# A change to a kernel

A Trainium2 kernel in Tile. Each change is traced through the code before it is run; then its result is given, and at the end why.

## The inputs

From the reference program:

~~~python
D_MODEL = 2048
BATCH = 1
SEQ = 256
DEPTH = 1
GDN_HEADS = 8
GDN_DK = D_MODEL // 16
GDN_DV = D_MODEL // GDN_HEADS
GDN_QK = GDN_HEADS * GDN_DK
GDN_V = GDN_HEADS * GDN_DV
CONV_WIDTH = 4
RET_HEADS = 8
RET_DK = D_MODEL // 16
RET_DV = D_MODEL // RET_HEADS
RET_QK = RET_HEADS * RET_DK
RET_V = RET_HEADS * RET_DV
ROPE_BASE = 10000.0
CHUNK = 64
D_FF = ((8 * D_MODEL // 3 + 255) // 256) * 256
EPS = 1e-6
IN_SPLITS = (2 * GDN_QK + GDN_V, GDN_V, GDN_HEADS, GDN_HEADS,
             RET_QK, RET_QK, RET_V, RET_V, D_MODEL, D_MODEL)
N_IN = sum(IN_SPLITS)
kernel_name = "hybrid_gdn_retention_gated_merge"
_drawn_inputs = setup_inputs
def setup_inputs(seed: int = 0) -> dict:
    key = jax.random.key(seed)
    ks = jax.random.split(key, 16)
    f32 = jnp.float32
    x = jax.random.normal(ks[0], (BATCH, SEQ, D_MODEL), f32)
    norm1_w = 1.0 + 0.02 * jax.random.normal(ks[1], (DEPTH, D_MODEL), f32)
    w_in = jax.random.normal(ks[2], (DEPTH, D_MODEL, N_IN), f32) * D_MODEL ** -0.5
    conv_w = jax.random.normal(ks[3], (DEPTH, CONV_WIDTH, 2 * GDN_QK + GDN_V), f32) * CONV_WIDTH ** -0.5
    a_log = jnp.log(jax.random.uniform(ks[4], (DEPTH, GDN_HEADS), f32, 1.0, 16.0))
    dt = jnp.exp(jax.random.uniform(ks[5], (DEPTH, GDN_HEADS), f32, float(np.log(1e-3)), float(np.log(1e-1))))
    dt_bias = dt + jnp.log(-jnp.expm1(-dt))
    gdn_norm_w = 1.0 + 0.02 * jax.random.normal(ks[6], (DEPTH, GDN_DV), f32)
    ret_norm_w = 1.0 + 0.02 * jax.random.normal(ks[7], (DEPTH, RET_V), f32)
    w_out = jax.random.normal(ks[8], (DEPTH, D_MODEL, D_MODEL), f32) * D_MODEL ** -0.5
    norm2_w = 1.0 + 0.02 * jax.random.normal(ks[9], (DEPTH, D_MODEL), f32)
    w_gate = jax.random.normal(ks[10], (DEPTH, D_MODEL, D_FF), f32) * D_MODEL ** -0.5
    w_up = jax.random.normal(ks[11], (DEPTH, D_MODEL, D_FF), f32) * D_MODEL ** -0.5
    w_down = jax.random.normal(ks[12], (DEPTH, D_FF, D_MODEL), f32) * D_FF ** -0.5
    norm_f_w = 1.0 + 0.02 * jax.random.normal(ks[13], (D_MODEL,), f32)
    return {"x": x, "norm1_w": norm1_w, "w_in": w_in, "conv_w": conv_w, "a_log": a_log,
            "dt_bias": dt_bias, "gdn_norm_w": gdn_norm_w, "ret_norm_w": ret_norm_w,
            "w_out": w_out, "norm2_w": norm2_w, "w_gate": w_gate, "w_up": w_up,
            "w_down": w_down, "norm_f_w": norm_f_w}
def setup_inputs(seed=0):
    import zlib
    import numpy as np
    out = dict(_drawn_inputs(seed))
    spreads = {}
    factors = {'norm1_w': 3.097,
     'gdn_norm_w': 26.863,
     'ret_norm_w': 26.787,
     'norm2_w': 12.971,
     'norm_f_w': 7.703}
    for name, (base, spread) in spreads.items():
        noise = np.random.default_rng([zlib.crc32(name.encode()), seed]).standard_normal(out[name].shape)
        drawn = base * np.exp(spread * noise) if base else spread * noise
        out[name] = __import__('jax').numpy.asarray(drawn.astype(out[name].dtype))
    for name, factor in factors.items():
        out[name] = (out[name] * factor).astype(out[name].dtype)
    return out
~~~

## The kernel

This version passes the check below. Parts that the changes do not touch are left out, as marked.

~~~python
from contextlib import ExitStack
import concourse.bass as bass
import concourse.tile as tile
from concourse import mybir
from concourse._compat import with_exitstack
F32 = mybir.dt.float32
F32R = mybir.dt.float32r
AF = mybir.ActivationFunctionType
ALU = mybir.AluOpType
P = 128
D = 2048
KT = D // P
S = 256
NC = S // P
EPS = 1e-6
# ... lines 16 to 18 left out
NWARM = 10
HOLD, SUMS_AT = 2, 14
EARLY = 28
Q2 = 2
SQ = 4
W_AT0, W_AT, W_TR0, W_TR = 6, 1, 5, 1
PAUSE_M, PAUSE_P = 2, 2
SP_BEFORE, SP_AFTER = 2, 1
SBLK = [(), (2, 3), (2, 3), (3,)]
SPOS = [(), ((7, 7), (16, 8)), ((6, 9), (15, 9)), ((10, 14),)]
SIDE = [(b, i) for b in range(NBLK) for i in SBLK[b]]
# ... lines 30 to 41 stand in the diff
C_MK = C_IC + 32
C_COS = C_MK + 5 * 32
C_SIN = C_COS + S
C_END = C_SIN + S
@with_exitstack
def kernel_body(
    ctx: ExitStack, tc: tile.TileContext,
    xT, wab, wqk, wtm, wsm, wout, wgate, wup, wst, wdown,
    w1, w2, wf, convw, alog, dtb, gnw, rnw, cst, dmat, out,
):
    nc = tc.nc
    V, A_, PE, G = nc.vector, nc.scalar, nc.tensor, nc.gpsimd
    PSUM = bass.MemoryType.PSUM
    con = ctx.enter_context(tc.tile_pool(name="con", bufs=1))
    wts = ctx.enter_context(tc.tile_pool(name="wts", bufs=2))
    act = ctx.enter_context(tc.tile_pool(name="act", bufs=1))
    pp = ctx.enter_context(tc.tile_pool(name="pp", bufs=2, space=PSUM))
    mx = ctx.enter_context(tc.tile_pool(name="mx", bufs=2, space=PSUM))
    sp = ctx.enter_context(tc.tile_pool(name="sp", bufs=4, space=PSUM))
    turns_of = {"unit": 0, "mix": 0}
    sp_free = []
    def ps_sums(name):
        return sp.tile([P, 512], F32, tag="sp", name=name)
# ... lines 65 to 70 left out
    def ps_mix(name):
        if first[0] and unit[0] < EARLY:
            return ps_turn("mix", [("mx", mx), ("pp", pp)], name)
        return ps_turn("mix", [("mx", mx), ("sp", sp)] if sums_away() else [("mx", mx)], name)
    def ps_unit(name):
# ... lines 76 to 80 left out
    def find_free():
        pair = [u[1] == PAIR for u in units]
        sp_free[:] = [not any(pair[max(0, i - SP_AFTER):i + SP_BEFORE]) for i in range(len(units))]
        busy = [i for i, p in enumerate(pair) if p]
        for i in busy:
            if i + 1 < len(units) and any(pair[i + 1:i + 8]):
                for k in range(i, i + 8):
                    sp_free[min(k, len(units) - 1)] = False
    units = []
    loaded = []
    events = {}
    done = [0]
# ... lines 93 to 95 left out
    def wtile(tag, name, dt=F32R):
        bufs = WBUFS[tag]
        if tag in more:
            pool, n = more[tag]
            n[0] += 1
            if n[0] % (bufs + 1) == 0:
                return pool.tile([P, 2048], dt, tag=tag, name=f"{tag}_{name}")
        return wts.tile([P, 2048], dt, tag=tag, name=f"{tag}_{name}", bufs=bufs)
    fetched = []
    def fetch_next(pieces=1):
        i = len(fetched)
        src, n, name, _ = units[i]
        raw = wtile("raw", name, F32)
        fetched.append(raw)
        if n == PAIR:
            fetch_pair(src, raw)
# ... lines 112 to 118 stand in the diff
    split_ins = {}
    def split_part(i, r):
        _, n, name, _ = units[i]
        if len(parts) == i:
            parts.append((wtile("hi", name), wtile("lo", name)))
        hi, lo = parts[i]
        w = fetched[i][:, 256:2048] if n == PAIR else fetched[i]
        ia = A_.activation(hi[:, r], w[:, r], AF.Copy)
        iv = V.tensor_tensor(out=lo[:, r], in0=w[:, r], in1=hi[:, r].bitcast(F32), op=ALU.subtract)
        split_ins[i] = ia.ins, iv.ins
    def load_next(pieces=1):
# ... lines 130 to 132 left out
        if len(parts) == i:
            split_part(i, slice(0, 1792 if units[i][1] == PAIR else units[i][1]))
        loaded.append(parts[i])
    def fetch_pair(src, raw):
        rv = raw.rearrange("p (s n) -> p s n", s=8)
        nc.sync.dma_start(raw[:, 0:1024], src)
        V.tensor_tensor(out=rv[:, 4:6], in0=rv[:, 0:1].to_broadcast([P, 2, 256]), in1=rv[:, 1:3], op=ALU.subtract)
        V.tensor_tensor(out=rv[:, 6], in0=rv[:, 2], in1=rv[:, 4], op=ALU.subtract)
        V.tensor_tensor(out=rv[:, 7], in0=rv[:, 3], in1=rv[:, 6], op=ALU.subtract)
    def after(n, fn):
        events.setdefault(done[0] + n, []).append(fn)
    def chain(gen):
        def step():
            try:
                next(gen)
            except StopIteration:
                return
            after(1, step)
        step()
    def run_units(upto=None):
        while unit[0] < (len(units) if upto is None else upto):
            i = unit[0]
            ahead = i + 1 + (AHEAD if first[0] else AHEAD2)
            while len(fetched) < min(len(units), ahead + FETCH):
                fetch_next()
            while len(loaded) < min(len(units), ahead):
                load_next()
            hi, lo = loaded[i]
            loaded[i] = fetched[i] = parts[i] = None
            unit[0] += 1
            done[0] += 1 if units[i][1] != PAIR or not first[0] else 0
            units[i][3](hi, lo)
            for fn in events.pop(done[0], []):
                fn()
    def flush():
        while events:
            done[0] += 1
            for fn in events.pop(done[0], []):
                fn()
    def feature_major(src, nk, ah, al, name, evac):
        o = []
        def begin():
            o.append(ps_unit(f"ps_{name}")[:, :S])
        def products(hi, lo, k0, k1):
            for k in range(k0, k1):
                PE.matmul(o[0], hi[:, k * P:(k + 1) * P], ah[:, k, :], start=(k == 0), stop=False)
                PE.matmul(o[0], hi[:, k * P:(k + 1) * P], al[:, k, :], start=False, stop=False)
            for k in range(k0, k1):
                PE.matmul(o[0], lo[:, k * P:(k + 1) * P], ah[:, k, :], start=False, stop=(k == nk - 1))
        def compute(hi, lo):
            begin()
            g = nk if unit[0] != 3 or not first[0] else nk // Q2
            for k in range(0, nk, g):
                products(hi, lo, k, k + g)
            evac(o[0])
        compute.steps = begin, products, lambda: evac(o[0])
        units.append((src, nk * P, name, compute))
    def start_pair(before):
        c = [units[i][3].steps for i in range(2)]
        for i in range(2):
            fetched.append(wtile("raw", units[i][2], F32))
            parts.append((wtile("hi", units[i][2]), wtile("lo", units[i][2])))
            loaded.append(parts[i])
        for q in range(4):
            before(q)
            r = slice(512 * q, 512 * q + 512)
            for i in range(2):
                nc.sync.dma_start(fetched[i][:, r], units[i][0][:, r])
                split_part(i, r)
        def both(*_):
            for begin, _, _ in c:
# ... lines 204 to 207 left out
            for _, _, end in c:
                end()
        w = parts[:2]
        units[0] = units[0][:3] + (lambda hi, lo: None,)
        units[1] = units[1][:3] + (both,)
    def token_major(src, uh, ul, name, evac, bank):
        pst = []
        def part(kg):
            def compute(hi, lo):
                if kg == 0:
                    pst.extend(bank(f"ps_{name}_{c}") for c in range(NC))
                for c in range(NC):
                    for j in range(4):
                        k = kg * 4 + j
                        w = hi[:, j * 512:(j + 1) * 512]
                        PE.matmul(pst[c], uh[:, k, c * P:(c + 1) * P], w, start=(k == 0), stop=False)
                        PE.matmul(pst[c], ul[:, k, c * P:(c + 1) * P], w, start=False, stop=False)
                for c in range(NC):
                    for j in range(4):
                        k = kg * 4 + j
                        PE.matmul(pst[c], uh[:, k, c * P:(c + 1) * P], lo[:, j * 512:(j + 1) * 512],
                                  start=False, stop=(k == KT - 1))
                if kg == 3:
                    evac(pst)
# ... lines 232 to 237 stand in the diff
        def lhs(h):
            def a(j, k, c):
                return (ah if h else al)[:, 2 * j + k, c * P:(c + 1) * P]
            def m(j, i):
                return (sh if h else sl)[:, j, i]
            return (
                (lambda j: a(j, 0, 0), 0, 2, 0),
                (lambda j: a(j, 1, 0), 2, 0, 0),
                (lambda j: a(j, 1, 1), 6, 1, 0),
                (lambda j: m(j, 0), 3, 3, 0),
                (lambda j: m(j, 1), 5, 0, 1),
# ... lines 249 to 251 left out
        def part(j):
            def compute(hi, lo):
                if j == 0:
                    T.extend(ps_sums(f"pst_{name}_{i}") for i in range(4))
                for w, h in ((hi, True), (hi, False), (lo, True)):
                    for op, slot, bank, half in lhs(h):
                        PE.matmul(T[bank][:, half * S:(half + 1) * S], op(j), w[:, slot * 256:(slot + 1) * 256],
                                  start=(j == 0 and w is hi and h and half == 0),
                                  stop=(j == KT // 2 - 1 and w is lo), skip_group_check=True)
                if j == KT // 2 - 1:
                    if before:
                        before()
                    finish()
            return compute
        def two(t):
            return t.rearrange("p (a b) -> p a b", a=2)
        def finish():
            Z, s1 = zt(name)
            A_.activation(s1, T[2][:, 0:S], AF.Copy)
            V.tensor_tensor(out=Z[:, 0:2], in0=two(T[0]), in1=s1.unsqueeze(1).to_broadcast([P, 2, S]), op=ALU.add)
            V.tensor_tensor(out=Z[:, 2], in0=T[2][:, S:], in1=Z[:, 1], op=ALU.add)
            V.tensor_tensor(out=Z[:, 3:5], in0=T[3][:, 0:S].unsqueeze(1).to_broadcast([P, 2, S]), in1=Z[:, 1:3],
                            op=ALU.add)
            V.tensor_tensor(out=Z[:, 2:4], in0=two(T[1]), in1=Z[:, 2:4], op=ALU.add)
            then((Z[:, 0:4:3], Z[:, 2:5:2]))
        return [(src[j], PAIR, f"{name}_{j}", part(j)) for j in range(KT // 2)]
    def token_sums(hw, sm, shq, slq):
        A = hw.rearrange("p (a b) t -> p a b t", a=2)
        a11, a21, a12, a22 = A[:, :, 0, 0:P], A[:, :, 0, P:S], A[:, :, 1, 0:P], A[:, :, 1, P:S]
        V.tensor_tensor(out=sm[:, :, 0], in0=a21, in1=a22, op=ALU.add)
        V.tensor_tensor(out=sm[:, :, 2], in0=a21, in1=a11, op=ALU.subtract)
        V.tensor_tensor(out=sm[:, :, 1], in0=sm[:, :, 0], in1=a11, op=ALU.subtract)
        V.tensor_tensor(out=sm[:, :, 3], in0=a12, in1=sm[:, :, 1], op=ALU.subtract)
        def fl4(t):
            return t.rearrange("p a b t -> p (a b t)")
        A_.activation(fl4(shq), fl4(sm), AF.Copy)
        V.tensor_tensor(out=fl4(slq), in0=fl4(sm), in1=fl4(shq).bitcast(F32), op=ALU.subtract)
    def spread(main, other, lead=1, tail=0):
        out, k = [], 0
        span = max(len(main) - lead - tail, 1)
        for i, u in enumerate(main):
            out.append(u)
            upto = min(len(other), max(0, (i + 1 - lead) * len(other) // span)) if i + 1 > lead else 0
            while k < upto:
                out.append(other[k])
                k += 1
        return out + other[k:]
    w1s = con.tile([P, KT], F32, name="w1s")
    cs = con.tile([P, C_END], F32, name="cs")
    ident = cs[:, C_ID:C_ID + P]
    uincl = cs[:, C_U:C_U + P]
    lstr = cs[:, C_L:C_L + P]
    ones = con.tile([P, P], F32, name="ones")
    V.memset(ones, 1.0)
    wz = wts.tile([P, 2048], F32R, tag="lo", name="wz", bufs=WBUFS["lo"])
# ... lines 307 to 311 left out
    mhalf = con.tile([P, 16], F32, name="mhalf")
# ... lines 313 to 315 left out
    def rms_scale(ss, r, name):
        t = con.tile([P, NC], F32, tag="rms_t", name=f"rms_{name}")
        V.tensor_scalar(out=t, in0=ss, scalar1=1.0 / D, scalar2=EPS, op0=ALU.mult, op1=ALU.add)
        G.tensor_tensor(out=r, in0=t, in1=mhalf[:, :NC], op=ALU.pow)
        pb = ps_mix(f"rb_{name}")
        dg = con.tile([P, NC, P], F32, tag="rms_d", name=f"dg_{name}")
        for c in range(NC):
            V.tensor_scalar(out=dg[:, c], in0=ident, scalar1=r[:, c:c + 1], scalar2=None, op0=ALU.mult)
            PE.matmul(pb[:, c * P:(c + 1) * P], ones, dg[:, c], start=True, stop=True)
        return pb
    uh = act.tile([P, KT, S], F32R, tag="a0", name="uh")
    ul = act.tile([P, KT, S], F32R, tag="a1", name="ul")
    xs = act.tile([P, KT, S], F32, tag="a2", name="xs")
    xq = act.tile([P, KT, S], F32, tag="a3", name="xq")
# ... lines 330 to 332 left out
    def t1(name, n=S):
        return mixp.tile([P, 260], F32, tag="t1", name=name, bufs=T1B)[:, :n]
    def t2(name):
        return mixp.tile([P, 512], F32, tag="t2", name=name, bufs=T2B)
    def mt(shape, tag, name, dt=F32):
        return mixp.tile(shape, dt, tag=tag, name=name)
# ... lines 339 to 350 left out
    def z_tiles(name):
        return mt([P, 5, S], "Z", f"Z_{name}"), t1(f"s1_{name}")
    def flat(t):
        return t.rearrange("p a b -> p (a b)")
    def v4(ps, n=P):
        return ps[:, :4 * n].rearrange("p (a b) -> p a b", a=4)
    def cb4(off, n):
        return cs[:, off:off + n].unsqueeze(1).to_broadcast([P, 4, n])
    def conv_unit(b, i, name, dst, then):
        def evac(o):
            if done[0] <= HOLD + 1:
                after(HOLD + 1 - done[0], lambda: finish(o))
            else:
                finish(o)
        def finish(o):
            cb = t1(f"cb_{name}", S + 3)
            G.memset(cb[:, 0:3], 0.0)
            V.tensor_tensor(out=cb[:, 3:], in0=o, in1=rstd_b, op=ALU.mult)
            cv = t1(f"cv_{name}")
            w = cvw[:, b * 8 + i]
            A_.activation(cv, cb[:, 0:S], AF.Copy, scale=w[:, 0:1])
            for j in range(1, 4):
                V.scalar_tensor_tensor(out=cv, in0=cb[:, j:j + S], scalar=w[:, j:j + 1], in1=cv,
                                       op0=ALU.mult, op1=ALU.add)
            sg = t1(f"sg_{name}")
            A_.activation(sg, cv, AF.Sigmoid)
            d = dst()
            V.tensor_tensor(out=d, in0=cv, in1=sg, op=ALU.mult)
            then(d)
# ... lines 380 to 385 left out
    class Merged:
        def __init__(self, part):
            self.part = part
        def __getitem__(self, r):
            _, k, t = r
            return mm[k // (KT // 2)][:, self.part, k % (KT // 2), t]
# ... lines 392 to 399 left out
    def sums_of_u():
        mm["ush"] = act.tile([P, KT // 2, 4, P], F32R, tag="a3", name="ush")
        for q in range(4):
            sa, sv = split_ins[unit[0]]
            with tc.issue_after(sa), tc.issue_after(sv):
                hw = mt([P, 5, S], "Z", f"hw_{q}")[:, 0:4]
                for j in range(4):
                    A_.activation(hw[:, j], xs[:, 4 * q + j], AF.Copy, scale=w1s[:, 4 * q + j:4 * q + j + 1])
                sm = mt([P, NC, 512], "oa", f"sm_{q}").rearrange("p a (b t) -> p a b t", b=4)
# ... lines 409 to 411 left out
    class LateSums:
        def __getitem__(self, r):
            return mm["ush"][r]
    def block(b):
        hs = slice(2 * b, 2 * b + 2)
        T = {}
        def norms(kind, src):
# ... lines 419 to 423 left out
            for p in range(4):
                A_.activation(t1(f"jn_{kind}{b}{p}", P), ps[:, p * P:(p + 1) * P], AF.Square,
                              accum_out=s0[:, p // 2, p % 2:p % 2 + 1])
            ss = mt([P, NC, 2], f"ss{kind}", f"sse_{kind}{b}")
# ... lines 428 to 443 left out
        def head_then(nxt=None, wait=1):
            def then(d):
                if nxt:
                    after(wait, nxt)
            return then
        def triangle():
# ... lines 450 to 539 left out
            vs, qT, at = T["vs"], T["q"], T["at"]
            oa = T["oa"] = mt([P, NC, 512], "oa", f"oa_{b}")
            def two(name, lhs, rhs):
                ps = ps_mix(f"{name}_{b}")
                for h in range(2):
                    PE.matmul(ps[:, h * S:(h + 1) * S], lhs(h), rhs(h), start=True, stop=True)
                return ps
# ... lines 547 to 574 left out
            for c in range(NC):
                for h in range(2):
                    jk = t1(f"jk_{b}_{c}_{h}")
# ... lines 578 to 580 left out
            V.tensor_scalar(out=rqs, in0=T["rq"], scalar1=DK ** -0.5, scalar2=None, op0=ALU.mult)
# ... lines 582 to 593 left out
        def attn():
# ... lines 595 to 604 left out
            at = T["at"] = mt([P, 4, P], "at", f"at_{b}")
# ... lines 606 to 609 left out
        def v_then(h, d):
            def then(vt):
                T[f"vt{h}{d}"] = vt
                if d == 1:
                    after(2 if b == 0 and h == 0 else 1, lambda: v_tokens(h))
            return then
        def v_tokens(h):
# ... lines 617 to 622 left out
            for d in range(2):
                for c in range(NC):
                    PE.transpose(out=pv[:, c * S + d * P:c * S + (d + 1) * P], in_=T[f"vt{h}{d}"][:, c * P:(c + 1) * P],
                                 identity=ident)
# ... lines 627 to 629 left out
        def rot_evac(i):
            def evac(o):
                if i == 0:
                    T["rot"] = mt([P, 4, S], "rv", f"rot_{b}")
                ra = t1(f"ra_{b}_{i}")
                rb_ = t1(f"rb_{b}_{i}")
                V.tensor_tensor(out=ra, in0=o, in1=cosr, op=ALU.mult)
                V.tensor_tensor(out=rb_[0:64], in0=o[64:128], in1=sinr[64:128], op=ALU.mult)
                V.tensor_tensor(out=rb_[64:128], in0=o[0:64], in1=sinr[0:64], op=ALU.mult)
                V.tensor_tensor(out=T["rot"][:, i], in0=ra, in1=rb_, op=ALU.add)
                if i == 3:
                    after(1, scores)
# ... lines 642 to 686 left out
        def gate_evac(i, which, silu):
            def evac(pst):
                if which + "_done" not in T:
                    after(1, lambda: evac(pst))
                    return
                left[0] -= 1
                if left[0] == 0 and b == NBLK - 1:
                    with tc.high_priority(offset=100):
                        run(pst)
                else:
                    run(pst)
            def run(pst):
                o = T[which]
                for c in range(NC):
                    sg = halves(t2(f"gs_{b}_{i}_{c}"))
# ... lines 702 to 708 left out
                        mm["last"] = V.tensor_tensor(out=halves(T["oa"][:, c]), in0=halves(T["oa"][:, c]),
                                                     in1=halves(T["ob"][:, c]), op=ALU.add).ins
# ... lines 711 to 718 left out
        def merge(j):
# ... lines 720 to 723 left out
            for i in range(2):
                for c in range(NC):
                    f = (2 * j + i) * P
                    PE.transpose(out=ps[:, i * S + c * P:i * S + (c + 1) * P], in_=oa[:, c, f:f + P],
                                 identity=ident)
            if b // 2 not in mm:
                if j == 0:
                    mm["wait"] = flat(mt([P, 5, S], "Z", "wait"))
                A_.activation(mm["wait"][:, 512 * j:512 * j + 512], ps, AF.Copy)
# ... lines 733 to 747 left out
        sides = []
        evacs = [rv_evac] + [gate_evac(i, *g) for i, g in
                             enumerate((("ob", True), ("ob", False), ("oa", True), ("oa", False)))]
        for i, evac in enumerate(evacs):
# ... lines 752 to 754 left out
            else:
                token_major(wtm[MAIN.index((b, i))], uh, ul, f"t{i}" + n,
                            lambda pst, evac=evac: evac([t.rearrange("p (a b) -> p a b", a=2) for t in pst]),
# ... lines 758 to 760 left out
        else:
            src, m, name, compute = units[start]
            units[start] = src, m, name, lambda hi, lo: (compute(hi, lo), prefetch())
        main = units[start:]
        del units[start:]
        return main, sides
    mains, streams = [], []
    for b in range(NBLK):
        main, sides = block(b)
        for i, side in enumerate(sides):
            streams.append((len(mains) + SPOS[b][i][0], SPOS[b][i][1], side))
        mains += main
    for at, over, side in reversed(streams):
# ... lines 774 to 811 left out
        V.tensor_tensor(out=cosr, in0=cosr, in1=rstd_b, op=ALU.mult)
        V.tensor_tensor(out=sinr, in0=sinr, in1=rstd_b, op=ALU.mult)
    def decay():
        V.tensor_tensor(out=wabs, in0=wabs, in1=w1s.unsqueeze(2).to_broadcast([P, KT, 32]), op=ALU.mult)
        pabT = ps_mix("pabT")
        for k in range(KT):
            r = slice(32 * (k % 4), 32 * (k % 4) + 32)
            PE.matmul(pabT[r, 0:S], wabs[:, k], xs[:, k], start=(k < 4), stop=(k >= KT - 4), skip_group_check=True)
        abT = t1("abT")
        V.tensor_copy(abT, pabT[:, 0:S])
        yield
        pab = ps_mix("pab")
        for c in range(NC):
            PE.matmul(pab[:, c * 16:(c + 1) * 16], abT[:, c * P:(c + 1) * P], cs[:, C_IC:C_IC + 16],
# ... lines 826 to 831 left out
        V.tensor_tensor(out=av, in0=ab[:, :, 8:16], in1=dt8.unsqueeze(1).to_broadcast([P, NC, 8]), op=ALU.add)
        A_.activation(beta, ab[:, :, 0:8], AF.Sigmoid)
# ... lines 834 to 838 left out
        A_.activation(tex, tabs, AF.Exp, scale=-1.0)
        tln = mt([P, NC, 8], "tln", "tln")
        A_.activation(tln, tex, AF.Ln, bias=1.0)
        sp = mt([P, NC, 8], "sp", "sp")
        gt = mt([P, NC, 8], "gt", "gt")
        V.scalar_tensor_tensor(out=sp, in0=av, scalar=0.0, in1=tln, op0=ALU.max, op1=ALU.add)
        V.scalar_tensor_tensor(out=gt, in0=sp, scalar=-1.0, in1=ea.unsqueeze(1).to_broadcast([P, NC, 8]),
                               op0=ALU.mult, op1=ALU.mult)
        gflat = gt.rearrange("p c h -> p (c h)")
        yield
        pe_ = ps_mix("pe")
        PE.matmul(pe_[:, 0:16], uincl, gflat, start=True, stop=True)
        PE.matmul(pe_[:, 16:32], lstr, gflat, start=True, stop=True)
        A_.activation(eg.rearrange("p c h -> p (c h)"), pe_[:, 0:16], AF.Exp)
        A_.activation(el.rearrange("p c h -> p (c h)"), pe_[:, 16:32], AF.Exp)
        V.tensor_scalar(out=neg, in0=eg, scalar1=-1.0, scalar2=None, op0=ALU.mult)
        for b in range(NBLK):
            pd = ps_mix(f"pd_{b}")
            lg = v4(t2(f"lg_{b}"))
            for p in range(4):
                c, h = p // 2, 2 * b + p % 2
                V.tensor_scalar(out=lg[:, p], in0=lstr, scalar1=gt[:, c, h:h + 1], scalar2=None, op0=ALU.mult)
                PE.matmul(pd[:, p * P:(p + 1) * P], lg[:, p], uincl, start=True, stop=True)
            A_.activation(flat(Ei[:, b]), pd, AF.Exp)
            V.tensor_tensor(out=Ei[:, b], in0=Ei[:, b], in1=uincl.unsqueeze(1).to_broadcast([P, 4, P]), op=ALU.mult)
    events.setdefault(SUMS_AT, []).append(lambda: chain(sums_of_u()))
    events.setdefault(HOLD + 1, []).insert(0, lambda: (input_norm(), after(1, lambda: chain(decay()))))
    run_units()
    flush()
    mix.__exit__(None, None, None)
    units.clear()
    loaded.clear()
    fetched.clear()
    parts.clear()
    events.clear()
    done[0] = unit[0] = 0
    first[0] = False
    mh, ml = Merged(0), Merged(1)
# ... lines 877 to 883 stand in the diff
        nc.scalar.dma_start(w2s, w2)
        wfs = ffn.tile([P, KT], F32, name="wfs")
        nc.scalar.dma_start(wfs, wf)
        hh = act.tile([P, KT, S], F32R, tag="a0", name="hh")
# ... lines 888 to 1063 stand in the diff
            load_next()
        run_units(MAN0)
# ... lines 1066 to 1078 stand in the diff
    cst = np.zeros((P, C_END), np.float32)
    cst[:, C_ID:C_ID + P] = np.eye(P)
    cst[:, C_U:C_U + P] = i[:, None] <= i[None, :]
    cst[:, C_L:C_L + P] = i[:, None] > i[None, :]
    r, j = (i % 32)[:, None], np.arange(32)[None, :]
    cst[:, C_IC:C_IC + 32] = r == j
    def level(r, j, s):
        return (r // (2 * s) == j // (2 * s)) & ((r // s) % 2 == 1) & ((j // s) % 2 == 0)
    cst[:, C_MK:C_MK + 32] = level(j, r, 1)
    for lv in range(1, 5):
        cst[:, C_MK + 32 * lv:C_MK + 32 * lv + 32] = level(r, j, 1 << lv)
# ... lines 1090 to 1099 left out
    dm = np.concatenate([dm[:, :P, :], dm[:, P:, P:]], axis=2)
    dm = dm.reshape(NBLK, 2, P, 3 * P).transpose(0, 2, 1, 3)
    return cst, np.ascontiguousarray(dm.astype(np.float32))
def kernel(**inputs):
# ... lines 1104 to 1109 left out
    def cols(w, idx):
        k, n = w.shape[0] // P, w.shape[1] // P
        t = w.reshape(k, P, n, P).transpose(2, 1, 0, 3).reshape(n, P, k * P)
        return t if idx is None else t[idx]
    def pairs(ws):
        t = np.stack(ws, axis=1).reshape(KT // 2, 2, P, len(ws), 2, 256)
        t = np.stack([t[:, i, :, :, j] for i, j in ((0, 1), (0, 0), (1, 1), (1, 0))], axis=3)
        return t.transpose(2, 0, 1, 3, 4).reshape(len(ws), KT // 2, P, 1024)
    def groups(w):
        return pairs([w[:, g * P:g * P + 512] for g in SGRP])
# ... lines 1120 to 1135 left out
    conv = a["conv_w"][0].T.reshape(32, P, 4)[sum(gdn, [])].transpose(1, 0, 2)
    cst, dmat = _constants()
    ops = dict(
        xT=x.T.reshape(KT, P, S).transpose(1, 0, 2), wab=wab, wqk=wqk, wtm=wtm, wsm=wsm,
        wout=cols(a["w_out"][0], None), wgate=cols(a["w_gate"][0], STD), wup=cols(a["w_up"][0], STD),
        wst=np.stack([groups(a["w_gate"][0]), groups(a["w_up"][0])], axis=1),
        wdown=cols(a["w_down"][0], None), w1=vec(a["norm1_w"]), w2=vec(a["norm2_w"]), wf=vec(a["norm_f_w"]),
# ... lines 1143 to 1147 left out
    for name, v in ops.items():
        v = np.ascontiguousarray(v)
        arrays[f"in_{name}_dram"] = v
        args.append(nc.dram_tensor(f"in_{name}_dram", v.shape, mybir.dt.from_np(v.dtype), kind="ExternalInput").ap())
    args.append(nc.dram_tensor("out_0_dram", (P, KT, S), F32, kind="ExternalOutput").ap())
# ... lines 1153 to 1156 left out
    return np.ascontiguousarray(o.transpose(2, 1, 0).reshape(1, S, D)).astype(f32, copy=False)
~~~

## The check

Each version is built for the chip and then run in the instruction-level simulator with its race detector on. The run must end, and the outputs must be finite and agree with the reference within bounds. A version can fail by a data race, a semaphore race, a deadlock, NaN or inf, wrong values, a read of memory that it has not written, or a refusal by the build. The simulator fills memory that was never written with NaN and refuses most reads of bytes that still belong to an earlier tile. Tile gives a tile its slot at its first write; tiles of one tag take their slots in the order in which the code first writes them, while other ready work may be reordered; a deadlock over slots is found when the kernel is built.

## Change 1, to the kernel above

~~~diff
--- before.py
+++ after.py
@@ -30,12 +30,15 @@
 MAIN = [(b, i) for b in range(NBLK) for i in range(5) if i not in SBLK[b]]
 MAN0 = 30
 DLY, STEP = 1, 2
-PARTS = [(0, 11, 0), (11, 22, 1), (22, 33, 1), (33, 44, 2)]
-FPOS = [(14, 20), (36, 19), (57, 18), (79, 22)]
-STD = [f for k0, k1, n in PARTS for f in range(k0 + 4 * n, k1)]
-SGRP = [k0 + 4 * g for k0, _, n in PARTS for g in range(n)]
+PARTS = [(0, 3), (3, 6), (6, 9), (9, 11)]
+PLAIN = [0, 2, 5, 8]
+NGRP = 11
+STD = [4 * g + i for g in PLAIN for i in range(4)]
+SGRP = [4 * g for g in range(NGRP) if g not in PLAIN]
+ROW = [(("group", 0), [1]), (("group", 2), [3]), (("down", 0), [4]), (("group", 5), [6]), (("down", 1), [7]),
+       (("group", 8), [9]), (("down", 2), [10]), (("down", 3), [])]
 WBUFS = dict(raw=3, hi=2, lo=2)
-T1B, T2B, F1B = 6, 2, 4
+T1B, T2B = 6, 2
 AHEAD, AHEAD2, FETCH = 1, 2, 1
 C_ID, C_U, C_L = 0, 128, 256
 C_IC = 384
@@ -112,7 +115,10 @@
             return
         for q in range(pieces):
             r = slice(q * n // pieces, (q + 1) * n // pieces)
-            nc.sync.dma_start(raw[:, r], src[:, r])
+            if len(src.shape) == 3:
+                nc.sync.dma_start(raw[:, :n].rearrange("p (f n) -> p f n", f=4), src)
+            else:
+                nc.sync.dma_start(raw[:, r], src[:, r])
             if pieces > 1:
                 split_part(i, r)
     parts = []
@@ -232,6 +238,35 @@
             return compute
         for kg in range(4):
             units.append((src[kg], 2048, f"{name}_{kg}", part(kg)))
+    def token_major_tiles(src, operand, groups, name, evac, bank, by_chunk=False):
+        pst = []
+        def part(i, g):
+            def compute(hi, lo):
+                uh, ul = operand(g)
+                last = i == len(groups) - 1
+                if i == 0:
+                    pst.extend(bank(f"ps_{name}_{c}") for c in range(NC))
+                def products(c, w, x, start, stop):
+                    w = w.rearrange("p (f k n) -> p k f n", f=4, k=4)
+                    for k in range(4):
+                        for q, u in enumerate(x):
+                            PE.matmul(pst[c], u[:, k, c * P:(c + 1) * P], w[:, k],
+                                      start=(start and k == 0 and q == 0), stop=(stop and k == 3))
+                for c in range(NC):
+                    products(c, hi, (uh, ul), i == 0, False)
+                    if by_chunk and last:
+                        products(c, lo, (uh,), False, True)
+                        evac(c, pst[c])
+                if by_chunk and last:
+                    return
+                for c in range(NC):
+                    products(c, lo, (uh,), False, last)
+                if last:
+                    for c in range(NC):
+                        evac(c, pst[c])
+            return compute
+        for i, g in enumerate(groups):
+            units.append((src(g).rearrange("f p n -> p f n"), 2048, f"{name}_{i}", part(i, g)))
     def strassen(src, x, zt, name, then, before=None):
         ah, al, sh, sl = x
         T = []
@@ -877,7 +912,7 @@
     with tc.tile_pool(name="ffn", bufs=1) as ffn:
         for tag in WBUFS:
             more[tag] = ffn, [0]
-        hT = ffn.tile([P, KT, S], F32, name="hT")
+        hT = ffn.tile([P, 24, S], F32, tag="f", name="hT")
         for q in range(2):
             nc.scalar.dma_start(hT[:, 8 * q:8 * q + 8], xT[:, 8 * q:8 * q + 8])
         w2s = ffn.tile([P, KT], F32, name="w2s")
@@ -888,176 +923,161 @@
         hl = act.tile([P, KT, S], F32R, tag="a1", name="hl")
         sh = act.tile([P, KT // 2, 4, P], F32R, tag="a2", name="sh")
         sl = act.tile([P, KT // 2, 4, P], F32R, tag="a3", name="sl")
-        rb2 = ffn.tile([P, S], F32, name="rb2")
+        y = ffn.tile([P, NC, D], F32, name="y")
         rt2 = ffn.tile([P, NC], F32, name="rt2")
-        accs = [ffn.tile([P, S], F32, tag="acc", name="acc0")]
-        def t1(name):
-            return ffn.tile([P, S], F32, tag="t1", name=name, bufs=F1B)
-        squares = []
-        def add_square(acc, src, f, name):
-            if f == 0:
-                A_.activation(acc, src, AF.Square)
-                return
-            s2 = t1(f"s2_{name}")
-            A_.activation(s2, src, AF.Square)
-            if f < KT - 1:
-                V.tensor_tensor(out=acc, in0=acc, in1=s2, op=ALU.add)
-            else:
-                squares[:] = [acc, s2]
-        def token_squares(name):
-            ps = ps_mix(f"ss_{name}")
-            for i, sq in enumerate(squares):
-                for c in range(NC):
-                    PE.matmul(ps[:, c:c + 1], sq[:, c * P:(c + 1) * P], ones[:, 0:1], start=(i + c == 0), stop=(i == 1),
-                              skip_group_check=True)
-            return ps[:, :NC]
-        def norm2():
-            ss = token_squares("n2")
-            def finish():
-                V.tensor_copy(rb2, rms_scale(ss, rt2, "n2")[:, :S])
-            events.setdefault(done[0] + 1, []).insert(0, finish)
+        sq = [ffn.tile([P, NC, 4], F32, name=f"sq{i}") for i in range(2)]
+        def two(t):
+            return t.rearrange("p (a b) -> p a b", a=2)
+        def square(i, c, q, src):
+            junk = ffn.tile([P, 512], F32, tag="jk", name=f"jk{i}_{c}_{q}")
+            A_.activation(junk, src, AF.Square, accum_out=sq[i][:, c, q:q + 1])
+        def rstd(i, r, cs_):
+            n = f"{i}_{cs_.start}"
+            w = cs_.stop - cs_.start
+            t = ffn.tile([P, NC], F32, tag="rq", name=f"rq{n}", bufs=2)[:, :w]
+            V.tensor_reduce(out=t, in_=sq[i][:, cs_], axis=mybir.AxisListType.X, op=ALU.add)
+            V.tensor_scalar(out=t, in0=t, scalar1=1.0 / D, scalar2=EPS, op0=ALU.mult, op1=ALU.add)
+            G.tensor_tensor(out=r[:, cs_], in0=t, in1=mhalf[:, :w], op=ALU.pow)
         def wo_evac(f):
             def evac(o):
                 V.tensor_tensor(out=hT[:, f], in0=o, in1=hT[:, f], op=ALU.add)
                 A_.activation(hh[:, f], hT[:, f], AF.Copy, scale=w2s[:, f:f + 1])
                 V.scalar_tensor_tensor(out=hl[:, f], in0=hT[:, f], scalar=w2s[:, f:f + 1], in1=hh[:, f].bitcast(F32),
                                        op0=ALU.mult, op1=ALU.subtract)
-                add_square(accs[0], hT[:, f], f, f"wo{f}")
-                if f == KT - 1:
-                    after(1, norm2)
-                    after(1, lambda: chain(sums_of_h()))
+                if f % 4 == 3:
+                    after(1, lambda: turn_h(f // 4))
+                    after(2 if f == KT - 1 else 1, lambda: sums_of_h(f // 4))
             return evac
-        def sums_of_h():
-            for q in range(4):
-                hw = ffn.tile([P, 5, S], F32, tag="Z", name=f"hw{q}")[:, 0:4]
+        def turn_h(q):
+            for c in range(NC):
+                ps = ps_mix(f"py_{q}_{c}")
                 for j in range(4):
-                    A_.activation(hw[:, j], hT[:, 4 * q + j], AF.Copy, scale=w2s[:, 4 * q + j:4 * q + j + 1])
-                sm = ffn.tile([P, 2, 4, P], F32, tag="sg", name=f"sm{q}", bufs=2)
-                r = slice(2 * q, 2 * q + 2)
-                token_sums(hw, sm, sh[:, r], sl[:, r])
-                yield
+                    PE.transpose(out=ps[:, j * P:(j + 1) * P], in_=hT[:, 4 * q + j, c * P:(c + 1) * P], identity=ident)
+                A_.activation(y[:, c, 512 * q:512 * q + 512], ps, AF.Copy)
+                square(0, c, q, ps)
+            if q == 3:
+                after(1, lambda: rstd(0, rt2, slice(0, NC)))
+        def sums_of_h(q):
+            hw = ffn.tile([P, 5, S], F32, tag="Z", name=f"hw{q}")[:, 0:4]
+            for j in range(4):
+                A_.activation(hw[:, j], hT[:, 4 * q + j], AF.Copy, scale=w2s[:, 4 * q + j:4 * q + j + 1])
+            sm = ffn.tile([P, 2, 4, P], F32, tag="sg", name=f"sm{q}", bufs=2)
+            r = slice(2 * q, 2 * q + 2)
+            token_sums(hw, sm, sh[:, r], sl[:, r])
         def z_tiles(name):
-            return ffn.tile([P, 5, S], F32, tag="Z", name=f"Z_{name}"), t1(f"s1_{name}")
+            return ffn.tile([P, 5, S], F32, tag="Z", name=f"Z_{name}"), \
+                ffn.tile([P, S], F32, tag="s1", name=f"s1_{name}")
         fhl = {}
-        downs, turns = [0], []
+        downs, turns, turned = [0], [], []
+        part_of = {g: pi for pi, (g0, g1) in enumerate(PARTS) for g in range(g0, g1)}
+        last = len(PARTS) - 1
         def get_f(pi):
             if pi not in fhl:
-                k0, k1, _ = PARTS[pi]
-                fhl[pi] = [ffn.tile([P, k1 - k0, S], F32R, tag=t, name=f"{t}{pi}") for t in ("fh", "fl")]
+                if pi == last:
+                    t = act.tile([P, 16, S], F32R, tag="a3", name=f"f{pi}")
+                else:
+                    t = ffn.tile([P, 24, S], F32R, tag="f", name=f"f{pi}")
+                n = 4 * (PARTS[pi][1] - PARTS[pi][0])
+                fhl[pi] = t[:, :n], t[:, n:2 * n]
             return fhl[pi]
-        def strassen_group(pi, g):
+        def may_turn(g):
+            pi = part_of[g]
+            return sides_left[0] == 0 if pi == last else downs[0] >= pi
+        def run_turns():
+            for g, fn in list(turns):
+                if may_turn(g):
+                    turns.remove((g, fn))
+                    after(1, fn)
+        def group(g):
             H = {}
-            def gate_then(Z):
-                sg = H["sg"] = ffn.tile([P, 4, S], F32, tag="sg", name=f"sg_g{g}", bufs=2)
-                def one(c):
-                    v = sg[:, 2 * c:2 * c + 2]
-                    A_.activation(v, Z[c], AF.Sigmoid, scale=rt2[:, c:c + 1])
-                    V.scalar_tensor_tensor(out=v, in0=Z[c], scalar=rt2[:, c:c + 1], in1=v, op0=ALU.mult, op1=ALU.mult)
-                for c in range(NC):
-                    after(c * STEP, lambda c=c: one(c))
-            def up_then(Z):
-                sg = H["sg"]
-                def one(c):
-                    v = sg[:, 2 * c:2 * c + 2]
-                    V.scalar_tensor_tensor(out=v, in0=Z[c], scalar=rt2[:, c:c + 1], in1=v, op0=ALU.mult, op1=ALU.mult)
-                def end():
-                    if downs[0] >= pi:
-                        turn()
+            def gate(c, z):
+                if c == 0:
+                    H["sg"] = ffn.tile([P, 4, S], F32, tag="sg", name=f"sg_g{g}", bufs=2)
+                v = H["sg"][:, 2 * c:2 * c + 2]
+                A_.activation(v, z, AF.Sigmoid, scale=rt2[:, c:c + 1])
+                V.scalar_tensor_tensor(out=v, in0=z, scalar=rt2[:, c:c + 1], in1=v, op0=ALU.mult, op1=ALU.mult)
+            def up(c, z):
+                v = H["sg"][:, 2 * c:2 * c + 2]
+                V.scalar_tensor_tensor(out=v, in0=z, scalar=rt2[:, c:c + 1], in1=v, op0=ALU.mult, op1=ALU.mult)
+                if c == NC - 1:
+                    if may_turn(g):
+                        after(1, turn)
                     else:
-                        turns.append(turn)
-                for c in range(NC):
-                    after(c * STEP, lambda c=c: one(c))
-                after(1 + STEP, end)
+                        turns.append((g, turn))
             def turn():
-                fh, fl = get_f(pi)
+                fh, fl = get_f(part_of[g])
+                sg = H["sg"].rearrange("p a b -> p (a b)")
                 for m in range(2):
                     ps = ps_unit(f"ptr_g{g}_{m}")
                     for i in range(2):
                         f = (2 * m + i) * P
                         for c in range(NC):
                             PE.transpose(out=ps[:, i * S + c * P:i * S + (c + 1) * P],
-                                         in_=flat(H["sg"][:, 2 * c:2 * c + 2])[:, f:f + P], identity=ident)
-                    j = g - PARTS[pi][0] + 2 * m
+                                         in_=sg[:, 2 * c * S + f:2 * c * S + f + P], identity=ident)
+                    j = 4 * (g - PARTS[part_of[g]][0]) + 2 * m
                     A_.activation(flat(fh[:, j:j + 2]), ps, AF.Copy)
                     V.tensor_tensor(out=flat(fl[:, j:j + 2]), in0=ps, in1=flat(fh[:, j:j + 2]).bitcast(F32),
                                     op=ALU.subtract)
-            x, i = (hh, hl, sh, sl), SGRP.index(g)
-            return (strassen(wst[i, 0], x, z_tiles, f"sg{g}", gate_then) +
-                    strassen(wst[i, 1], x, z_tiles, f"su{g}", up_then))
-        pend = {}
-        def gate_ev(f):
-            def run(o):
-                gs = pend[f] = t1(f"gs{f}")
-                V.tensor_tensor(out=gs, in0=o, in1=rb2, op=ALU.mult)
-                sg = t1(f"sg{f}")
-                A_.activation(sg, gs, AF.Sigmoid)
-                V.tensor_tensor(out=gs, in0=gs, in1=sg, op=ALU.mult)
-            return lambda o: after(DLY, lambda: run(o))
-        def up_ev(pi, f):
-            def run(o):
-                fh, fl = get_f(pi)
-                j = f - PARTS[pi][0]
-                us = t1(f"us{f}")
-                V.tensor_tensor(out=us, in0=o, in1=rb2, op=ALU.mult)
-                V.tensor_tensor(out=us, in0=us, in1=pend.pop(f), op=ALU.mult)
-                A_.activation(fh[:, j], us, AF.Copy)
-                V.tensor_tensor(out=fl[:, j], in0=us, in1=fh[:, j].bitcast(F32), op=ALU.subtract)
-            return lambda o: after(0 if f == PARTS[pi][1] - 1 else DLY, lambda: run(o))
-        def down_ev(pi, f):
-            last = pi == len(PARTS) - 1
-            def run(o):
-                V.tensor_tensor(out=hT[:, f], in0=o, in1=hT[:, f], op=ALU.add)
-                if last:
-                    if f == 0:
-                        accs.append(ffn.tile([P, S], F32, tag="acc", name="acc1"))
-                    add_square(accs[1], hT[:, f], f, f"wd{f}")
-                    A_.activation(hT[:, f], hT[:, f], AF.Copy, scale=wfs[:, f:f + 1])
-                if f == KT - 1:
-                    downs[0] += 1
-                    for fn in turns:
-                        after(1, fn)
-                    turns.clear()
-            return lambda o: after(0 if last and f == KT - 1 else DLY, lambda: run(o))
+                turned.append(g)
+            return gate, up
+        def plain_group(g):
+            i = 4 * PLAIN.index(g)
+            for w, n, fn in zip((wgate, wup), "gu", group(g)):
+                token_major_tiles(lambda q, w=w: w[i:i + 4, :, 512 * q:512 * q + 512],
+                                  lambda q: (hh[:, 4 * q:4 * q + 4], hl[:, 4 * q:4 * q + 4]), range(4), f"w{n}{g}",
+                                  lambda c, ps, fn=fn: after(1 + c, lambda: fn(c, two(ps))), ps_unit)
+        sides_left = [0]
+        def strassen_group(g):
+            def then(fn, up):
+                def run(Z):
+                    for c in range(NC):
+                        after(c * STEP, lambda c=c: fn(c, Z[c]))
+                    if up:
+                        sides_left[0] -= 1
+                        run_turns()
+                return run
+            sides_left[0] += 1
+            i, (gate, up) = SGRP.index(4 * g), group(g)
+            return (strassen(wst[i, 0], (hh, hl, sh, sl), z_tiles, f"sg{g}", then(gate, False)) +
+                    strassen(wst[i, 1], (hh, hl, sh, sl), z_tiles, f"su{g}", then(up, True)))
+        def down(pi):
+            g0, g1 = PARTS[pi]
+            def operand(g):
+                assert g in turned, (g, turned)
+                return tuple(t[:, 4 * (g - g0):4 * (g - g0) + 4] for t in fhl[pi])
+            def evac(q):
+                def add(c, ps):
+                    v = y[:, c, 512 * q:512 * q + 512]
+                    V.tensor_tensor(out=v, in0=ps, in1=v, op=ALU.add)
+                    if pi == last:
+                        square(1, c, q, v)
+                def fn(c, ps):
+                    if pi == last and q == 3:
+                        add(c, ps)
+                        rstd(1, rtf, slice(c, c + 1))
+                        V.tensor_scalar(out=dgf[:, c], in0=ident, scalar1=rtf[:, c:c + 1], scalar2=None, op0=ALU.mult)
+                        return
+                    after(1 if pi == last else 1 + c, lambda: add(c, ps))
+                    if q == 3 and c == NC - 1:
+                        downs[0] += 1
+                        run_turns()
+                return fn
+            for q in range(4):
+                token_major_tiles(lambda g, q=q: wdown[4 * q:4 * q + 4, :, 512 * g:512 * g + 512], operand,
+                                  range(g0, g1), f"wd{pi}_{q}", evac(q), ps_unit, by_chunk=(pi == last and q == 3))
         def listed(make):
             n = len(units)
             make()
             got = units[n:]
             del units[n:]
             return got
+        rtf = ffn.tile([P, NC], F32, name="rtf")
+        dgf = ffn.tile([P, NC, P], F32, name="dgf")
         for f in range(KT):
             feature_major(wout[f], KT, mh, ml, f"wo{f}", wo_evac(f))
-        def plain(pi):
-            k0, k1, n = PARTS[pi]
-            for f in range(k0 + 4 * n, k1):
-                i = STD.index(f)
-                feature_major(wgate[i], KT, hh, hl, f"wg{f}", gate_ev(f))
-                feature_major(wup[i], KT, hh, hl, f"wu{f}", up_ev(pi, f))
-        def down(pi):
-            k0, k1, _ = PARTS[pi]
-            for f in range(KT):
-                def late(f=f):
-                    n = len(units)
-                    feature_major(wdown[f, :, k0 * P:k1 * P], k1 - k0, Late(pi, 0), Late(pi, 1), f"wd{pi}_{f}",
-                                  down_ev(pi, f))
-                late()
-        class Late:
-            def __init__(self, pi, i):
-                self.pi, self.i = pi, i
-            def __getitem__(self, r):
-                return fhl[self.pi][self.i][r]
-        def strassen_groups(pi):
-            k0, _, n = PARTS[pi]
-            return [strassen_group(pi, k0 + 4 * g) for g in range(n)]
-        mains = []
-        for pi in range(len(PARTS)):
-            if pi > 0:
-                mains += listed(lambda: down(pi - 1))
-            mains += listed(lambda: plain(pi))
-        sides = sum((strassen_groups(pi) for pi in range(len(PARTS))), [])
-        for (at, over), side in reversed(list(zip(FPOS, sides))):
-            mains[at:at + over] = spread(mains[at:at + over], side, 0, 0)
-        units.extend(mains)
-        down(len(PARTS) - 1)
+        for (kind, n), sides in ROW:
+            main = listed(lambda: (plain_group if kind == "group" else down)(n))
+            units.extend(spread(main, sum((strassen_group(g) for g in sides), []), 0, 3 if NGRP - 1 in sides else 0))
         find_free()
         load_next()
         with tc.issue_after(mm["last"]):
@@ -1066,13 +1086,17 @@
         with tc.manual_schedule(engines={nc.vector.engine}):
             run_units()
             flush()
-        rtf = ffn.tile([P, NC], F32, name="rtf")
-        pb = rms_scale(token_squares("nf"), rtf, "nf")
-        for q in range(8):
-            r = slice(2 * q, 2 * q + 2)
-            V.tensor_tensor(out=hT[:, r], in0=hT[:, r], in1=pb[:, :S].unsqueeze(1).to_broadcast([P, 2, S]),
-                            op=ALU.mult)
-            nc.sync.dma_start(out[:, r], hT[:, r])
+            oT = act.tile([P, KT, S], F32, tag="a2", name="oT")
+            for c in range(NC):
+                for q in range(4):
+                    ps = ps_sums(f"po_{c}_{q}")
+                    for j in range(4):
+                        f = 4 * q + j
+                        PE.matmul(ps[:, j * P:(j + 1) * P], y[:, c, f * P:(f + 1) * P], dgf[:, c], start=True, stop=True)
+                    V.tensor_tensor(out=oT[:, 4 * q:4 * q + 4, c * P:(c + 1) * P], in0=v4(ps),
+                                    in1=wfs[:, 4 * q:4 * q + 4].unsqueeze(2).to_broadcast([P, 4, P]), op=ALU.mult)
+                    nc.sync.dma_start(out[:, 4 * q:4 * q + 4, c * P:(c + 1) * P],
+                                      oT[:, 4 * q:4 * q + 4, c * P:(c + 1) * P])
 def _constants():
     import numpy as np
     i = np.arange(P)
~~~

### Trace

1. The hunks in order.
 - Constants: four parts of whole groups, PLAIN/SGRP, ROW; F1B and FPOS go.
 - `fetch_next`: a 3-D source into `raw`.
 - New `token_major_tiles`: two PSUM banks held over 3 or 4 units.
 - `hT` becomes [P,24,256] under tag "f", shared with the hidden activations.
 - New `y`, `sq`, `jk`, `rq`, `s1`, `dgf`; `rb2`, `acc`, `t1`, `fh`, `fl` go.
 - `sums_of_h` moves to every fourth wout unit; group, turn and down are rewritten.
 - The tail: matmuls of `y` with `dgf`, then `oT` under "a2" and 8 stores.

2. Weights. `cols` gives [n, P, k*P]. `wgate[i:i+4, :, 512q:512q+512]` is [4,128,512], rearranged to [128,4,512], and `raw[:, :2048]` viewed with f=4 is the same shape. In `products`, "p (f k n) -> p k f n" gives `w[:, k]` as [128,4,128], 512 moving columns of input tile 4q+k, against `u[:, k]` of `hh[:, 4q:4q+4]`. For down, group g covers hidden tiles 4g..4g+3, the slice 512g. STD row 4*PLAIN.index(g) and `SGRP.index(4 * g)` match the packing in `kernel`. A moving operand with two free dims into a 2-D bank is 512 elements on both sides; it is contiguous in runs of 128. Values agree.

3. Accumulation flags: start only at i==0, k==0, q==0 for each bank; hi precedes lo, stop on the last k of lo. Each c has its own bank, so one start cannot clear the other's bits; the Trainium skill's PSUM page says the first matmul clears the bank it writes. This closes.

4. Does `sums_of_h(0)`, now after wout unit 4, overwrite data that wout 5..15 still read? `Merged` reads `mm[0]` and `mm[1]`, 16 KiB each; their allocation is left out. The mix pool is closed, and `hh`/`hl` (a0, a1) are already written during wout, so a2 and a3 are the likely homes. Then `sh` must wait for wout 15. Is that a cycle? It would be one if the vector order were fixed: the `slq` subtraction would block the evacuation of wout 5. But `run_units(MAN0)` with MAN0=30 lies outside `manual_schedule`; 16 wout units and 14 more fall there. The evacuations do not depend on the sums, so they are ready and may pass the waiting ones. The first reader of `sh` is a Strassen unit after group 0's first unit, which needs none of the blocked results. No cycle.

5. Reads of `sh` before their write? wout 15 at count D sets `turn_h(3)` for D+1, `sums_of_h(3)` and `rstd` for D+2. Strassen unit j=0 runs at D+2 and reads rows 0, written by q=0; j=6 comes several units later. `rt2` is first read when the gate closes, at least four main units on. Closed.

6. Tag "f", one slot. `hT`'s last readers are `turn_h(3)` and `sums_of_h(3)`; `fhl[0]` is first written by a turn after a whole gate and up. `fhl[1]` needs `downs[0] >= 1`, which is set in the last evac of down 0, after its matmuls were written. Part 3 uses a3 with 16*256 = 4096 elements, the size of `sl`, and `may_turn` demands `sides_left[0] == 0`, so `sl`'s last product is already written. Closed.

7. Are groups turned before `assert g in turned`? `spread` is called with lead 0. Row 2: 8 mains, 16 sides; before the last main 14 sides are out, so 2 follow. Group 2's up at d gives c=1 at d+2 and the turn at d+3, after down 0's first unit, which uses group 0. Group 2 is the third unit: in time. Groups 5 and 8 repeat this. For row 7, tail 3 gives span 9; the sides end after main 9, three mains remain. Group 9 turns at d+1, group 10 at d+3, down 3 starts at d+4. In time.

8. Tag "sg", two slots. Groups 3 and 4 both pend over down 0. At its end group 3 turns at d'+1, group 4 at d'+5; group 5's tile is first written about four mains and their sides later. Groups 6 and 7 pend over down 1 likewise; group 9 pends while 8 is turned, and 10 takes the other slot. No third pending tile at any point.

9. PSUM. A turn takes two `ps_unit` tiles while an accumulation holds two, under fixed vector order. If `ps_unit` had only the two pp banks, the turn's subtraction would stand before the evacuation it waits for. Its body is left out; `ps_turn` takes lists of pools, but the printed lines do not give the list. With pp and mx there are four banks, two per tag: main takes one of each, the turn one of each. The next main waits for banks whose evacuations are earlier in vector order. No failure is established.

10. Space per partition, ffn. Old: 16384+1024+1024+4096+5120+8192+22528+24576 = 82944, plus about 192 of small tiles. New: 24576+16384+2048+5120+1024+8192+1024+24576 = 82944, plus about 320. Growth is roughly 128 bytes.

11. Engines. GpSimd's `pow` reads `t` and `mhalf`, both SBUF. Vector ops take one PSUM input each: `in0=z`, `in0=ps`, `v4(ps)`. ACT reads PSUM. Every `sq` slot gets its accum_out: q 0..3, c 0..1, before `tensor_reduce`. For the last down, q=2's adds run at t+1, and q=3 ends at t+2, where add, rstd and `dgf` follow in that order.

12. Tail. `y[:, c, f]` as the stationary operand against diagonal `dgf[:, c]` gives features by tokens, scaled by rstd; then `wfs`. `oT` in a2 follows `sh`, whose readers are done. The squares use unscaled `y`. The output matches [P, KT, S].

13. Weighing: slots, turn order and values hold where they are printed. The riskiest access is the early `sh` write, closed by `run_units(MAN0)` standing before the manual schedule; the bank choice in `ps_unit` and a small space growth remain as residual risks. The forecast is a pass.

Verdict before the run: it passes the check (chance of passing: 74 in 100).

### Result

The version passed the check. It also gave the right result on a Trainium2 chip.

## Why change 1 passed

A near version read memory that it had not written, or went out of bounds:

~~~text
RuntimeError: Attempt to read data for sbuf tensor sq1_8325 (id: 916) accessed memory that's potentially conflicting with
  - jk_3_0_1_8009 (line 369, id: 871)
~~~

From that version to this one:

~~~diff
--- before.py
+++ after.py
@@ -1058,5 +1058,5 @@
                         V.tensor_scalar(out=dgf[:, c], in0=ident, scalar1=rtf[:, c:c + 1], scalar2=None, op0=ALU.mult)
                         return
-                    after(1 + c, lambda: add(c, ps))
+                    after(1 if pi == last else 1 + c, lambda: add(c, ps))
                     if q == 3 and c == NC - 1:
                         downs[0] += 1
~~~

The near version broke at `sq[1]`, whose slots `square(1, c, q, v)` fills from `add` and `rstd(1, rtf, slice(c, c + 1))` reduces.

The last part is `(9, 11)`, so each output quarter `q` takes two units. If `q == 2` ends at count t, the second `q == 3` unit runs at t+2. There `by_chunk` calls `evac` inside the unit, and `run_units` calls `units[i][3](hi, lo)` before `events.pop(done[0], [])`.

`after(1 if pi == last else 1 + c, ...)` puts both `q == 2` adds at t+1, so all four slots of each chunk are written before the reduction. Tile tracks accesses in the order in which the code writes them, so a read written before its producer gets no wait on it.

In the near version `1 + c` put chunk 1's add among the events of t+2, after `rstd` for chunk 1 had been written. That reduction reads `sq[1][:, 1, 2]` with no writer yet, which is the message's read of `sq1`. The other tile, `jk_3_0_1`, is likely the mix phase's `jk = t1(f"jk_{b}_{c}_{h}")` for block 3, whose space `ffn` reuses. The near version on a chip: not run.

The trace in hindsight. The forecast was right. Step 11 decided it: "q=2's adds run at t+1, and q=3 ends at t+2", which recounts correctly with two units per quarter and is the point on which the near version failed. Step 1 is false in one count: it has `token_major_tiles` hold its banks over 3 or 4 units, but the last part `(9, 11)` holds them over two. The verdict did not rest on it, since step 11 counts two units. The other steps hold as written. The turn counts of steps 7 and 8 and both 82944-byte sums of step 10 recount as written.

Step 13 named the early `sh` write as the riskiest access, while the near run broke at `sq1`. Step 4 guessed the home of `mm`, and step 9 rested on the left-out bodies of `ps_unit` and `ps_turn`. The pass settles that the build found room, found no deadlock over slots or banks, and accepted the operands.

To carry over. Where partial sums are written by delayed callbacks and the last piece is reduced inside its own unit, count the callbacks' unit against the reducing unit for every chunk; a callback due at the same count comes after the unit's own code here.
